# A change to a kernel

A Trainium2 kernel in Tile. Each change is traced through the code before it is run; then its result is given, and at the end why.

## The inputs

From the reference program:

~~~python
D_MODEL = 1024
BATCH = 1
SEQ = 512
DEPTH = 2
CTX_LEN = 256
GRID_W = 64
HEAD_DIM = 64
N_MIXERS = 4
GROUP_WIDTH = D_MODEL // N_MIXERS
MIX_WIDTH = N_MIXERS * GROUP_WIDTH
N_MOD = 9
D_FF = 2816
SWA_HEADS = GROUP_WIDTH // HEAD_DIM
SWA_KV_HEADS = 2
SWA_WINDOW = 128
SWA_BLOCK = 128
SSD_HEADS = GROUP_WIDTH // HEAD_DIM
SSD_HEAD_DIM = HEAD_DIM
SSD_INNER = SSD_HEADS * SSD_HEAD_DIM
SSD_STATE = 128
SSD_BC_GROUPS = 2
SSD_CONV = 5
SSD_CHUNK = 128
SSD_CONV_CH = SSD_INNER + 2 * SSD_BC_GROUPS * SSD_STATE
DT_MIN = 0.001
DT_MAX = 0.1
GQA_HEADS = GROUP_WIDTH // HEAD_DIM
GQA_KV_HEADS = 2
GQA_BLOCK = 128
NA_HEADS = GROUP_WIDTH // HEAD_DIM
NA_ROWS = 8
NA_COLS = 16
ROPE_BASE = 10000.0
EPS = 1e-5
ALPHA = (2 * DEPTH) ** 0.25
BETA = (8 * DEPTH) ** -0.25
IN_WIDTH = sum(IN_SPLITS)
kernel_name = 'hybrid_parallel_group_diffusion_block'
_drawn_inputs = setup_inputs
def setup_inputs(seed: int = 0) -> dict:
    key = jax.random.key(seed)
    ks = jax.random.split(key, 24)
    f32 = jnp.float32
    D = D_MODEL
    L = DEPTH
    def nrm(k, shape, std):
        return jax.random.normal(k, shape, f32) * std
    dt0 = jnp.exp(jax.random.uniform(ks[16], (L, 2, SSD_HEADS), f32)
                  * (math.log(DT_MAX) - math.log(DT_MIN)) + math.log(DT_MIN))
    return {
        'x': nrm(ks[0], (BATCH, SEQ, D), 1.0),
        'c': nrm(ks[1], (BATCH, D), 1.0),
        'ctx': nrm(ks[2], (BATCH, CTX_LEN, D), 1.0),
        'c_ctx': nrm(ks[3], (D,), 1.0),
        'ada_w': nrm(ks[4], (L, D, N_MOD * D), 0.5 * D ** -0.5),
        'ada_b': nrm(ks[5], (L, N_MOD * D), 0.01),
        'ln_g': 1.0 + nrm(ks[6], (L, 3, D), 0.05),
        'ln_b': nrm(ks[7], (L, 3, D), 0.01),
        'ffn1_w_in': nrm(ks[8], (L, D, 2 * D_FF), D ** -0.5),
        'ffn1_w_out': nrm(ks[9], (L, D_FF, D), BETA * D_FF ** -0.5),
        'mix_w_in': nrm(ks[10], (L, D, IN_WIDTH), D ** -0.5),
        'mix_w_out': nrm(ks[11], (L, MIX_WIDTH, D), BETA * MIX_WIDTH ** -0.5),
        'mix_norm_g': 1.0 + nrm(ks[12], (L, MIX_WIDTH), 0.05),
        'swa_sink': nrm(ks[13], (L, SWA_HEADS), 1.0),
        'ssd_conv_w': nrm(ks[14], (L, SSD_CONV, 1, SSD_CONV_CH), SSD_CONV ** -0.5),
        'ssd_conv_b': nrm(ks[15], (L, SSD_CONV_CH), 0.01),
        'ssd_dt_bias': dt0 + jnp.log(-jnp.expm1(-dt0)),
        'ssd_A_log': jnp.log(jax.random.uniform(ks[17], (L, 2, SSD_HEADS), f32, 1.0, 16.0)),
        'ssd_D': 1.0 + nrm(ks[18], (L, SSD_HEADS), 0.1),
        'gqa_q_norm': 1.0 + nrm(ks[19], (L, HEAD_DIM), 0.05),
        'gqa_k_norm': 1.0 + nrm(ks[20], (L, HEAD_DIM), 0.05),
        'na_rpb': nrm(ks[21], (L, NA_HEADS, 2 * NA_ROWS - 1, 2 * NA_COLS - 1), 0.2),
        'ffn2_w_in': nrm(ks[22], (L, D, 2 * D_FF), D ** -0.5),
        'ffn2_w_out': nrm(ks[23], (L, D_FF, D), BETA * D_FF ** -0.5),
    }
def setup_inputs(seed=0):
    import zlib
    import numpy as np
    out = dict(_drawn_inputs(seed))
    spreads = {}
    factors = {'ada_b': 6.643,
     'mix_norm_g': 7.451,
     'swa_sink': 8.0,
     'ssd_conv_b': 8.0,
     'ssd_D': 8.0,
     'gqa_q_norm': 8.0,
     'gqa_k_norm': 8.0,
     'na_rpb': 8.0}
    for name, (base, spread) in spreads.items():
        noise = np.random.default_rng([zlib.crc32(name.encode()), seed]).standard_normal(out[name].shape)
        drawn = base * np.exp(spread * noise) if base else spread * noise
        out[name] = jnp.asarray(drawn.astype(out[name].dtype))
    for name, factor in factors.items():
        out[name] = (out[name] * factor).astype(out[name].dtype)
    return out
~~~

## The kernel

This version passes the check below. Parts that the changes do not touch are left out, as marked.

~~~python
from contextlib import ExitStack
from functools import partial
from itertools import chain, repeat
import numpy as np
import concourse.bass as bass
import concourse.tile as tile
from concourse import mybir
from concourse._compat import with_exitstack
F32 = mybir.dt.float32
F32R = mybir.dt.float32r
I32 = mybir.dt.int32
AF = mybir.ActivationFunctionType
ALU = mybir.AluOpType
AX = mybir.AxisListType
PSUM = bass.MemoryType.PSUM
P = 128
D = 1024
KD = D // P
NX = 512
NCTX = 256
NT = NX + NCTX
XT = (0, 1, 2, 3)
CT = (4, 5)
DEPTH = 2
DFF = 2816
NF = DFF // P
EPS = 1e-5
ALPHA = (2 * DEPTH) ** 0.25
NEG = -1e30
C_A, C_Z, C_XBC, C_C, C_D, C_BDT = 0, 512, 768, 1536, 2048, 2816
K_COS, K_SIN, K_SWA = 0, 256, 768
K_U, K_L, K_GT, K_LT = 1664, 1792, 1920, 2048
K_DT = 2176
K_N = 2184
BY_SUM = (0, 4, 1, 5, 2, 6, 3, 7)
K_ID, K_SEL = K_N, K_N + P
GATES = (2, 5, 8)
N_SLOTS = 2 * len(GATES)
K_ALL = K_SEL + 4 * N_SLOTS
M_IN, M_0, M_3 = 0, 384, 640
M_N = 896
def _constants():
# ... lines 43 to 68 left out
    qc = np.tile(np.arange(16), 8)[:, None]
    for off, b, chunks in ((M_IN, 1, (0, 1, 2)), (M_0, 0, (0, 1)), (M_3, 3, (2, 3))):
        for n, ch in enumerate(chunks):
            kc = 16 * ch + np.tile(np.arange(16), 8)[None]
# ... lines 73 to 76 left out
def bcast(ap, n):
    s = list(ap.shape)
    return ap.unsqueeze(len(s)).to_broadcast(s + [n])
def bcast1(ap, n):
    s = list(ap.shape)
    return ap.unsqueeze(1).to_broadcast([s[0], n] + s[1:])
def weave(*gs):
    gs = [iter(g) for g in gs]
    while gs:
        for g in list(gs):
            try:
                yield next(g)
            except StopIteration:
                gs.remove(g)
def side_by_side(a, na, b, nb):
    i = j = 0
    while i < na or j < nb:
        if j >= nb or (i < na and i * nb <= j * na):
            next(a, None)
            i += 1
        else:
            next(b, None)
            j += 1
    for g in (a, b):
        for _ in g:
            raise AssertionError("more steps than told")
class Block:
    def __init__(self, ctx, tc, t, out):
        self.ctx, self.tc, self.nc, self.t, self.out = ctx, tc, tc.nc, t, out
        self.n = 0
        self.side = None
        pool = lambda name, **kw: ctx.enter_context(tc.tile_pool(name=name, **kw))
        self.keep = pool("keep", bufs=1)
        self.wp = pool("wp", bufs=3)
        act = pool("act", bufs=1)
        self.act = (self.sb(act, [KD, NT], "acth", F32R), self.sb(act, [KD, NT], "actl", F32R))
        self.p2 = pool("p2", bufs=2, space=PSUM)
        self.p1 = pool("p1", bufs=2, space=PSUM)
        self.pp = pool("pp", bufs=2, space=PSUM)
    def name(self, s):
        self.n += 1
        return f"{s}_{self.n}"
    def sb(self, pool, shape, tag, dt=F32, **kw):
        return pool.tile([P] + list(shape), dt, tag=tag, name=self.name(tag), **kw)
    def ps1(self):
        return self.p1.tile([P, 512], F32, tag="ps1", name=self.name("ps1"))
    def psp(self):
        return self.pp.tile([P, 512], F32, tag="psp", name=self.name("psp"))
    def ps2(self):
        return self.p2.tile([P, 2, 512], F32, tag="ps2", name=self.name("ps2"))
    def pool(self, name, **kw):
        kw.setdefault("bufs", 1)
        return self.tc.tile_pool(name=self.name(name), reuse_waits="tile", **kw)
# ... lines 130 to 132 left out
        raw = self.sb(self.small, [512], "tmp", bufs=2)[:, :P]
# ... lines 134 to 161 left out
    def constants(self):
        nc, t, keep = self.nc, self.t, self.keep
        self.ada_bT.append(self.turned([t["ada_b"].rearrange("l (n c) -> l n c", c=P)[1]], "adabT1"))
        self.ones = self.sb(keep, [P], "ones")
        nc.vector.memset(self.ones, 1.0)
        self.zero = self.sb(keep, [1], "zero")
        nc.vector.memset(self.zero, 0.0)
        ln = self.turned([t["ln_g"].rearrange("l i (k c) -> (l i k) c", c=P),
                          t["ln_b"].rearrange("l i (k c) -> (l i k) c", c=P)], "lnT")
        self.ln_gT = ln[:, 0:48].rearrange("p (l i k) -> p l i k", l=2, i=3)
        self.ln_bT = ln[:, 48:96].rearrange("p (l i k) -> p l i k", l=2, i=3)
        sm = self.turned([t["mix_norm_g"].rearrange("l (k c) -> (l k) c", c=P),
                          t["ssd_conv_w"].rearrange("l w o (k c) -> (l w o k) c", c=P),
                          t["ssd_conv_b"].rearrange("l (k c) -> (l k) c", c=P)], "smT")
        self.normT = sm[:, 0:16].rearrange("p (l k) -> p l k", l=2)
        self.convwT = sm[:, 16:76].rearrange("p (l w k) -> p l w k", l=2, w=5)
        self.convbT = sm[:, 76:88].rearrange("p (l k) -> p l k", l=2)
        def spread(name, pat, n, tag):
            v = self.sb(keep, [n], tag)
            nc.sync.dma_start(v, t[name].rearrange(pat).unsqueeze(0).to_broadcast([P, n]))
            return v
        self.dtb = spread("ssd_dt_bias", "l d h -> (l d h)", 16, "dtb").rearrange("p (l e) -> p l e", l=2)
        self.A = spread("ssd_A_log", "l d h -> (l d h)", 16, "Aneg")
        nc.scalar.activation(self.A, self.A, AF.Exp)
        nc.vector.tensor_scalar_mul(self.A, self.A, -1.0)
        self.A = self.A.rearrange("p (l e) -> p l e", l=2)
        dd = spread("ssd_D", "l h -> (l h)", 8, "ssdd").rearrange("p (l k a) -> p l k a", l=2, k=2)
        self.Dp = self.sb(keep, [2, 2], "Dp")
        for a_ in range(2):
            nc.vector.tensor_copy(self.Dp[64 * a_:64 * a_ + 64], dd[64 * a_:64 * a_ + 64, :, :, a_])
        self.sink = spread("swa_sink", "l h -> (l h)", 8, "sink").rearrange("p (l h) -> p l h", l=2)
        self.nsink = self.sb(keep, [2, 4], "nsink")
        nc.vector.tensor_scalar_mul(self.nsink, self.sink, -1.0)
    def ada_batch(self, l, ns, pool, at_once=()):
        nc, t = self.nc, self.t
        gates = ns[0] // 2 in GATES
        slots = [2 * GATES.index(n // 2) + n % 2 for n in ns] if gates else range(len(ns))
        state = {}
        def chunk(i, hf):
            if i == 0 and hf == 0:
                state["ps"] = self.ps1()
            ps = state["ps"]
            c0 = 2 * (N_SLOTS - 1 - slots[i])
            at = 4 * hf
            for j in range(len(at_once[i][hf]) if at_once else 2):
                w = at_once[i][hf][j] if at_once else self.sb(pool, [2, 512], "araw")
                kk, at = at, at + w.shape[1]
                nc.sync.dma_start(w, t["ada_w"][l, kk * P:at * P, ns[i] * 512:(ns[i] + 1) * 512]
                                  .rearrange("(k p) c -> p k c", p=P))
                for k in range(kk, at):
                    g = k % 4
                    nc.tensor.matmul(ps[32 * g:32 * g + 32, :], lhsT=self.cs[:, k, c0:c0 + 32], rhs=w[:, k - kk, :],
                                     start=i == 0 and k < 4, stop=i == len(ns) - 1 and k >= 4)
            if hf and i == len(ns) - 1:
                place(ps)
        def place(ps):
            rows = self.sb(pool, [512], "arow", bufs=1)
            nc.scalar.copy(rows, ps)
            p2 = self.ps1()
            if gates:
                for n, s in zip(ns, slots):
                    nc.sync.dma_start(rows[16 + s:17 + s, :], t["ada_b"][l:l + 1, n * 512:(n + 1) * 512])
                m = 2 * N_SLOTS
                nc.tensor.matmul(p2[:m, :], lhsT=self.sel[:, m:], rhs=rows, start=True, stop=True)
                nc.vector.tensor_copy(rows[:m], p2[:m, :])
                for n, s in zip(ns, slots):
                    nc.sync.dma_start(self.mrow[l, n // 6, :, n % 2 * 512:(n % 2 + 1) * 512], rows[2 * s:2 * s + 2])
                return
            m = 2 * len(ns)
            for j in range(4):
                nc.tensor.matmul(p2[:, m * j:m * j + m], lhsT=rows[:, j * P:(j + 1) * P], rhs=self.sel[:, :m],
                                 start=True, stop=True)
            src = p2[:, :4 * m].rearrange("p (j n s) -> p n j s", j=4, s=2)
            for i, n in enumerate(ns):
                k0 = 4 * (n % 2)
                nc.vector.tensor_tensor(self.mT[:, l, n // 2, k0:k0 + 4, :], src[:, i],
                                        bcast(self.ada_bT[l][:, 4 * n:4 * n + 4], 2), op=ALU.add)
        return [partial(chunk, i, hf) for i in range(len(ns)) for hf in range(2)]
    def mod_affine(self, l, i, halves=((0, KD),), into=None):
        nc = self.nc
        nl, m = (l + 1, 0) if i == 2 else (l, 3 * (i + 1))
        gs, bs = into or (self.sb(self.keep, [2, KD], tag, bufs=2) for tag in ("affg", "affb"))
        for lo, hi in halves:
            g, b = gs[:, :, lo:hi], bs[:, :, lo:hi]
            sh, sc = (self.mT[:, nl, m + j, lo:hi].rearrange("p k s -> p s k") for j in (0, 1))
            nc.vector.tensor_scalar(g, sc, 1.0, None, op0=ALU.add)
            if i < 0:
                nc.vector.tensor_copy(b, sh)
            else:
                nc.vector.tensor_tensor(b, g, bcast1(self.ln_bT[:, l, i, lo:hi], 2), op=ALU.mult)
                nc.vector.tensor_tensor(b, b, sh, op=ALU.add)
                nc.vector.tensor_tensor(g, g, bcast1(self.ln_gT[:, l, i, lo:hi], 2), op=ALU.mult)
        return gs, bs
    def weights(self, src, shape):
        a, b = shape
        raw = self.sb(self.wp, [1024], "wraw", bufs=2)[:, :a * b].rearrange("p (a b) -> p a b", a=a)
        self.nc.sync.dma_start(raw, src)
        n = min(a, 512 // b)
        return [w for i in range(0, a, n) for w in self.split_slot(raw[:, i:i + n])]
    def split_slot(self, raw, slot=None):
        _, a, b = raw.shape
        h, lo = (z[:, :a * b].rearrange("p (a b) -> p a b", a=a) for z in slot or (
            self.sb(self.wp, [512], x, F32R, bufs=6) for x in ("wh", "wl")))
        self.nc.scalar.copy(h, raw)
        self.nc.vector.tensor_tensor(lo, raw, h.bitcast(F32), op=ALU.subtract)
        return [(h[:, i], lo[:, i]) for i in range(a)]
    def mm3(self, out, a, b, start, stop):
        mm = self.nc.tensor.matmul
        mm(out, lhsT=a[0], rhs=b[0], start=start, stop=False)
        mm(out, lhsT=a[0], rhs=b[1], start=False, stop=False)
        return mm(out, lhsT=a[1], rhs=b[0], start=False, stop=stop)
    def xk(self, k, lo, hi):
        return self.act[0][:, k, lo:hi], self.act[1][:, k, lo:hi]
    def open_res(self):
        self.res_cm = self.pool("res")
        p = self.res_cm.__enter__()
        self.res = [self.sb(p, [D], f"res{i}") for i in range(6)]
    def close_res(self):
        self.res_cm.__exit__(None, None, None)
    def load_streams(self, tiles):
        t = self.t
        for i in tiles:
            src = t["x"][0, i * P:(i + 1) * P] if i < 4 else t["ctx"][0, (i - 4) * P:(i - 3) * P]
            self.nc.sync.dma_start(self.res[i], src)
    def scale_input(self):
        for r in self.res:
            self.nc.vector.tensor_scalar(r, r, ALPHA, None, op0=ALU.mult)
            yield
    def spill_res(self, n):
        for _ in self.behind:
            pass
        self.away = self.tc.dram_tile([n, P, D], F32, name=self.name("away"))
        for i in range(n):
            self.nc.sync.dma_start(self.away[i], self.res[i])
    def fetch_res(self, n):
        for i in range(n):
            self.nc.sync.dma_start(self.res[i], self.away[i])
    def new_sums(self, pool, tiles):
        self.half = n = len(tiles) * P // 2
        self.y = [self.sb(pool, [2 * n], f"S{k}") for k in range(KD)]
    def turn(self, tiles, aff, ks=range(KD)):
        nc = self.nc
        s = 0 if tiles[0] < 4 else 1
        n = len(tiles) * P
        lo = tiles[0] * P
        g, b = aff
        for k in ks:
            ps = self.ps1()
            for i, t in enumerate(tiles):
                nc.tensor.transpose(ps[:, i * P:(i + 1) * P], self.res[t][:, k * P:(k + 1) * P], self.ident)
            y = self.y[k][:, lo:lo + n]
            nc.scalar.activation(y, ps[:, :n], AF.Identity, scale=g[:, s, k:k + 1], bias=b[:, s, k:k + 1])
            h, l = self.xk(k, lo, lo + n)
            (nc.scalar.copy if k % 2 else nc.vector.tensor_copy)(h, y)
            nc.vector.tensor_tensor(l, y, h.bitcast(F32), op=ALU.subtract)
    def rsqrt(self, tmp, x, n, mul=1.0):
        nc = self.nc
        v, r, w = (self.sb(tmp, [12], f"rs{i}", bufs=2)[:, :n] for i in range(3))
        nc.vector.tensor_scalar(v, x, mul, EPS, op0=ALU.mult, op1=ALU.add)
        nc.vector.tensor_scalar(r.bitcast(I32), v.bitcast(I32), 1, None, op0=ALU.logical_shift_right)
        nc.vector.tensor_scalar(r.bitcast(I32), r.bitcast(I32), -1, 0x5F3759DF, op0=ALU.mult, op1=ALU.add)
        for _ in range(3):
            nc.vector.tensor_tensor(w, r, r, op=ALU.mult)
            nc.vector.scalar_tensor_tensor(w, w, -0.5, v, op0=ALU.mult, op1=ALU.mult)
            nc.vector.scalar_tensor_tensor(r, w, 1.5, r, op0=ALU.add, op1=ALU.mult)
        return r
    def stats(self, t, dh, tmp, gain=None):
        nc = self.nc
        z = self.res[t]
# ... lines 331 to 334 left out
        if dh == 0:
            return
        if gain or t % 2 == 0:
            self.mv = self.sb(tmp, [2, 2], "bnmv", bufs=2)
        mv = self.mv[:, 0 if gain else t % 2]
        nc.vector.bn_aggr(mv, st.rearrange("p a b -> p (a b)"))
        if gain and t == 3:
            nc.vector.scalar_tensor_tensor(z, z, mv[:, 0:1], gain[0], op0=ALU.subtract, op1=ALU.mult)
            r = self.rsqrt(tmp, mv[:, 1:2], 1)
            for lo, hi in ((0, 512), (512, D)):
                y = z[:, lo:hi]
                nc.vector.scalar_tensor_tensor(y, y, r, gain[1][:, lo:hi], op0=ALU.mult, op1=ALU.add)
                nc.sync.dma_start(self.out[0, t * P:(t + 1) * P, lo:hi], y)
            return
        if not gain and t % 2 == 0:
            return
        tiles = (t,) if gain else (t - 1, t)
        n = len(tiles)
        r = self.rsqrt(tmp, self.mv[:, :n, 1], n)
        m = self.sb(tmp, [2], "bnm", bufs=2)[:, :n]
        nc.vector.scalar_tensor_tensor(m, self.mv[:, :n, 0], -1.0, r, op0=ALU.mult, op1=ALU.mult)
        for i, u in enumerate(tiles):
            for lo, hi in ((0, 512), (512, D)) if gain else ((0, D),):
                y = self.res[u][:, lo:hi]
                nc.scalar.activation(y, y, AF.Identity, scale=r[:, i:i + 1], bias=m[:, i:i + 1])
                if gain:
                    engine = nc.vector if t == 2 and lo else nc.gpsimd
                    for x, op in zip(gain, (ALU.mult, ALU.add)):
                        engine.tensor_tensor(y, y, x[:, lo:hi], op=op)
                    nc.sync.dma_start(self.out[0, t * P:(t + 1) * P, lo:hi], y)
    def gain(self, l, i, tmp, tags):
        gb = [self.sb(tmp, [D], tag) for tag in tags]
        for x, name in zip(gb, ("ln_g", "ln_b")):
            self.nc.sync.dma_start(x, self.t[name][l, i].unsqueeze(0).to_broadcast([P, D]))
        return gb
    def rescale(self, l, i, tiles, tmp):
        nc = self.nc
        gb = self.gain(l, i, self.side or tmp, ("mrow0", "mrow1"))
        for x in gb:
            nc.scalar.mul(x, x, ALPHA)
        for t in tiles:
            for lo, hi in ((0, 512), (512, D)):
                for x, op in zip(gb, (ALU.mult, ALU.add)):
                    r = self.res[t][:, lo:hi]
                    nc.gpsimd.tensor_tensor(r, r, x[:, lo:hi], op=op)
            yield
    def add(self, t, dh, acc, mrow, tmp, norm, gain=None):
        nc = self.nc
        y = self.sb(tmp, [512], "tmp", bufs=2)
        nc.vector.tensor_tensor(y, acc, mrow[0 if t < 4 else 1][:, dh * 512:(dh + 1) * 512], op=ALU.mult)
        r = self.res[t][:, dh * 512:(dh + 1) * 512]
        nc.vector.tensor_tensor(r, r, y, op=ALU.add)
        if norm:
            self.stats(t, dh, tmp, gain)
    def branch_out(self, l, i, tiles, steps, a_of, w_of, mrow, tmp, todo=None):
        chunks = [k for s in steps for k in s]
        self.bn = {}
        norm = todo is not None
        for dh in range(2):
            lead = steps if not (norm and dh) else steps[:-3]
            acc = {}
            if lead:
                acc[0], acc[1] = self.psp(), self.psp()
                two = self.ps2(), self.ps2()
                for t in tiles[2:]:
                    acc[t] = two[t % 2][:, t // 2 - 1]
            for s in lead:
                w = w_of(s, dh)
                for j, k in enumerate(s):
                    for t in tiles:
                        self.mm3(acc[t], a_of(k, t), w[j], k == chunks[0], k == chunks[-1])
            if lead is steps:
                for t in tiles:
                    self.add(t, dh, acc[t], mrow, tmp, norm)
                continue
            w = {s: w_of(s, dh) for s in steps[-3:]}
            last = [(k, w[s][j]) for s in steps[-3:] for j, k in enumerate(s)]
            for t in tiles:
                for k, wk in last:
                    end = self.mm3(acc[t], a_of(k, t), wk, k == chunks[0], k == chunks[-1])
                    if k == chunks[-2]:
                        self.follow(todo, t - 2, end)
                self.add(t, dh, acc[t], mrow, tmp, norm)
            self.follow(todo, tiles[-1], end)
        if norm:
            self.behind = self.rescale(l, i, tiles, tmp)
            for _ in XT if len(tiles) == 6 else XT[:3]:
                next(self.behind)
    def follow(self, todo, upto, end):
        with self.tc.issue_after(end.ins):
            for t in [t for t in todo if t <= upto]:
                todo.pop(t)()
    def turns(self, aff, tmp, tiles):
        self.new_sums(tmp, tiles)
        first = XT if CT[0] in tiles else XT[:2]
        rest = tiles[len(first):]
        return {first[-1]: lambda: self.turn(first, aff), rest[-1]: lambda: self.turn(rest, aff, BY_SUM)}
    def mod_rows(self, l, which, pool, streams):
        rows = []
        for s in streams:
            r = self.sb(pool, [D], f"mrow{s}")
            self.nc.sync.dma_start(r, self.mrow[l, which, s].unsqueeze(0).to_broadcast([P, D]))
            rows.append(r)
        return rows
    def left(self, name):
        n = self.half
        if name in ("S2", "S3", "S4"):
            return [tuple(z[:, int(name[1]) - 2] for z in s) for s in self.S]
        k0, lo = {"A11": (0, 0), "A12": (4, 0), "S1": (0, n), "A21": (0, n), "A22": (4, n)}[name]
        return [self.xk(k0 + k, lo, lo + n) for k in range(4)]
    def sums(self, pool):
# ... lines 446 to 448 left out
        x = [z[:, i] for z in (self.sb(pool, [2, 512], "wrax", bufs=2)[:, :, :n] for _ in range(2)) for i in range(2)]
        sub = partial(nc.vector.tensor_tensor, op=ALU.subtract)
        def split(to, z):
            nc.scalar.copy(to[0], z)
            sub(to[1], z, to[0].bitcast(F32))
        for k in range(4):
            (a11, a21), (a12, a22) = ((y[:, :n], y[:, n:]) for y in (self.y[k], self.y[k + 4]))
            s3, s2 = (self.sb(pool, [512], "tmp", bufs=2)[:, :n] if k % 2 else self.sb(pool, [n], tag)
                      for tag in ("e1", "e2"))
            s4 = self.sb(pool, [n], "e0")
            nc.gpsimd.tensor_tensor(x[k], a21, a22, op=ALU.add)
            sub(s3, a11, a21)
            sub(s2, a22, s3)
# ... lines 462 to 467 left out
        for to, z in zip(self.left("A21"), x):
            split(to, z)
        yield
    def plain_weights(self, l, w_in, f, j):
        c0 = j * DFF + f * P
        return self.weights(w_in[l, :, c0:c0 + P].rearrange("(k p) c -> p k c", p=P), (KD, P))
    def ffn_weights(self, l, w_in, f, pool):
        nc = self.nc
        where, tag = ((self.wp, "wraw"), (pool, "wrax"))[f % 2]
        x, y = (self.sb(where, [2, 4, P], tag, bufs=2) for _ in range(2))
        w = {}
        for kk, raw in enumerate((x, y)):
            for j in range(2):
                c0 = j * DFF + f * P
                nc.sync.dma_start(raw[:, j], w_in[l, kk * 512:(kk + 1) * 512, c0:c0 + P]
                                  .rearrange("(k p) c -> p k c", p=P))
        tt = nc.gpsimd.tensor_tensor
        def put(name, src):
            w[name] = self.split_slot(src)
        put("B11", x[:, 0])
        tt(x[:, 1], y[:, 1], x[:, 1], op=ALU.subtract)
        tt(x[:, 0], x[:, 1], x[:, 0], op=ALU.add)
        put("B21", y[:, 0])
        put("T2", x[:, 0])
        put("B22", y[:, 1])
        put("T3", x[:, 1])
        tt(y[:, 0], y[:, 0], x[:, 0], op=ALU.subtract)
        put("T4", y[:, 0])
        last = tt(y[:, 1], y[:, 1], x[:, 0], op=ALU.subtract)
        put("T1", y[:, 1])
        return w, last
    def ffn(self, l, w_in, w_out, which, i, with_ctx, pool, after, parts, extra=None, final=False, early=()):
        nc = self.nc
        early = list(early)
        extra = extra or {}
        mrow = None
        tiles = XT + CT if with_ctx else XT
        n = self.half
        room = max(hi - lo for lo, hi in parts)
        add = partial(nc.vector.tensor_tensor, op=ALU.add)
        mult = partial(nc.vector.tensor_tensor, op=ALU.mult)
        def plain(gate_up, cols):
            for k in BY_SUM if cols[0] else range(KD):
                for out, w in gate_up:
                    self.mm3(out, w[k], self.xk(k, *cols), k == 0, k == KD - 1)
        def gated(z, g):
            nc.scalar.activation(g, z[0], AF.Silu)
            mult(g, z[1], g)
        def store(g, f, lo):
            gh, gl = gT[0][:, f - lo], gT[1][:, f - lo]
            nc.scalar.copy(gh, g)
            nc.vector.tensor_tensor(gl, g, gh.bitcast(F32), op=ALU.subtract)
        def first(late):
            load = lambda f, j: early.pop(0) if early else self.plain_weights(l, w_in, f, j)
            m = NX if with_ctx else n
            x, c = (0, m), (m, 2 * n)
            px = [self.ps2()[:, :, :m] for f in range(2)]
# ... lines 525 to 536 left out
            store(g, 0, 0)
            next(late)
            w.append(load(1, 1))
            g = self.sb(pool, [2 * n], "ffg")
# ... lines 541 to 543 left out
            gated(by_row(px[1]), g[:, :m])
            store(g, 1, 0)
            next(late)
            next(late)
        def product(out, w, a):
            for k, (wk, ak) in enumerate(zip(w, self.left(a))):
                self.mm3(out, wk, ak, k == 0, k == 3)
            return out
        def winograd(f, g, rest):
            w, last = self.ffn_weights(l, w_in, f, pool)
            if with_ctx or f > 3:
                with self.tc.issue_after(last.ins):
                    next(self.behind, None)
            p1 = self.sb(pool, [n], "e0")
            nc.scalar.copy(p1, product(self.psp()[:, :n], w["B11"], "A11"))
            u, c12 = (self.sb(pool, [n], t) for t in ("e1", "e2"))
            add(g[:, :n], product(self.psp()[:, :n], w["B21"], "A12"), p1)
            nc.scalar.activation(g[:, :n], g[:, :n], AF.Silu)
            one, two = self.ps2()[:, :, :n], self.ps2()[:, :, :n]
            add(u, product(one[:, 0], w["T2"], "S2"), p1)
            add(c12, product(two[:, 0], w["B22"], "S4"), u)
            for e in rest:
                e()
            add(u, product(one[:, 1], w["T3"], "S3"), u)
            add(p1, product(two[:, 1], w["T4"], "A22"), u)
            nc.scalar.activation(g[:, n:], p1, AF.Silu)
            p5 = product(self.psp()[:, :n], w["T1"], "S1")
            add(c12, p5, c12)
            add(u, p5, u)
            mult(g[:, :n], g[:, :n], c12)
            mult(g[:, n:], g[:, n:], u)
        for lo, hi in parts:
            gT = tuple(self.sb(pool, [room, 2 * n], x, F32R) for x in ("gTh", "gTl"))
            if lo == 0:
                first(self.sums(pool))
            for f in range(max(lo, 2), hi):
                todo = extra.get(f, ())
                for e in todo[:1]:
                    e()
                g = self.sb(pool, [2 * n], "ffg")
                winograd(f, g, todo[1:])
                store(g, f, lo)
            if lo == 0:
                for _ in self.behind:
                    pass
            if mrow is None:
                mrow = self.mod_rows(l, which, pool, (0, 1) if with_ctx else (0,))
            a_of = lambda f, t: tuple(g[:, f - lo, t * P:(t + 1) * P] for g in gT)
            if hi < NF:
                self.branch_out(
                    l, i, tiles, [(f, f + 1) for f in range(lo, hi, 2)], a_of,
                    lambda s, dh: self.weights(w_out[l, s[0] * P:(s[0] + 2) * P, dh * 512:(dh + 1) * 512]
                                               .rearrange("(j p) c -> p j c", p=P), (2, 512)),
# ... lines 597 to 599 left out
            self.bn = {}
            gain = self.gain(l, i, pool, ("mrow1", "mrow2")) if final else None
            w = []
            for f in range(lo, hi):
# ... lines 604 to 611 left out
            for t in tiles:
                if t % 3 == 0:
                    pair = self.ps2(), self.ps2()
                two = [self.psp(), self.psp()] if t % 3 == 2 else [x[:, t % 3] for x in pair]
                for dh in range(2):
                    for f in range(lo, hi):
                        end = self.mm3(two[dh], a_of(f, t), w[f - lo][dh], f == lo, f == hi - 1)
                        if dh and f == hi - 2:
                            self.follow(todo, t - 2, end)
                    self.add(t, dh, two[dh], mrow, pool, True, gain)
            self.follow(todo, tiles[-1], end)
            if not final:
                self.behind = self.rescale(l, i, tiles, pool)
                for _ in XT:
                    next(self.behind)
    def project_channels(self, l, c0, ctx, two=None):
        w = self.weights(self.t["mix_w_in"][l, :, c0:c0 + P].rearrange("(k p) c -> p k c", p=P), (KD, P))
        px = self.psp() if two is None else two[:, 0]
        for k in range(KD):
            self.mm3(px, w[k], self.xk(k, 0, NX), k == 0, k == KD - 1)
        pc = None
        if ctx:
            pc = self.psp() if two is None else two[:, 1]
            for k in range(KD):
                self.mm3(pc[:, :NCTX], w[k], self.xk(k, NX, NT), k == 0, k == KD - 1)
        return px, pc
    def to_tokens(self, src, lo, hi, ps):
        for t in range(lo, hi):
            self.nc.tensor.transpose(ps[:, (t - lo) * P:(t - lo + 1) * P], src[:, t * P:(t + 1) * P], self.ident)
        return ps[:, :(hi - lo) * P]
    def to_channels(self, src, dst, ps):
        n = src.shape[1]
        for t in range(n):
            self.nc.tensor.transpose(ps[:, t * P:(t + 1) * P], src[:, t], self.ident)
        self.nc.scalar.copy(dst, ps[:, :n * P])
    def rope(self, src, cos, sin, tmp):
        nc = self.nc
        t1 = self.sb(tmp, [4, 2, 64], "tC")
        t2 = self.sb(tmp, [4, 2, 64], "tA")
        nc.vector.tensor_tensor(t1, src, cos.unsqueeze(2).to_broadcast([P, 4, 2, 64]), op=ALU.mult)
        s5, o5, sn = (z.rearrange("p e (x f i) -> p e x f i", x=2, f=2)
                      for z in (src.rearrange("p t h d -> p (t h) d"), t2.rearrange("p t h d -> p (t h) d"), sin))
        for f in range(2):
            nc.vector.tensor_tensor(o5[:, :, :, f], s5[:, :, :, 1 - f], sn[:, :, :, f], op=ALU.mult)
        nc.vector.tensor_tensor(t1, t1, t2, op=ALU.add)
        return t1.rearrange("p t h d -> p t (h d)")
    def tables(self):
        r = lambda k, n: self.cst[:, k:k + 64 * n].rearrange("p (t d) -> p t d", t=n)
        return r(K_COS, 4), r(K_SIN, 8)
    def projections(self, l, chunks):
        due = None
        for i, (c0, ctx, take, then) in enumerate(chunks):
            y = take(*self.project_channels(l, c0, ctx))
            if due:
                due()
            due = then and partial(then, y)
            if i == len(chunks) - 1 and due:
                due()
            yield
    def column(self, tmp, px, pc):
        y = self.sb(tmp, [NT], "pcol", bufs=2)
        self.nc.scalar.copy(y[:, :NX], px)
        if pc is not None:
            self.nc.vector.tensor_copy(y[:, NX:], pc[:, :NCTX])
        return y
    def values(self, v, y):
        for lo, hi in ((0, 4), (4, 6)):
            ps = self.to_tokens(y, lo, hi, self.psp())
            self.nc.vector.tensor_copy(v[:, lo:hi], ps.rearrange("p (t c) -> p t c", c=P))
    def project_swa(self, last, qkv, tmp):
        qT, kT, v = qkv
        cos, sin = self.tables()
        def then(dst, y):
            two = self.ps2()
            ps = self.to_tokens(y, 0, 4, two[:, 0]).rearrange("p (t h d) -> p t h d", t=4, h=2)
            self.to_channels(self.rope(ps, cos, sin, tmp), dst[:, :NX], two[:, 1])
        def take(dst, px, pc):
            if pc is not None:
                self.nc.vector.tensor_copy(dst[:, NX:], pc[:, :NCTX])
            return self.column(tmp, px, None)
        for i, dst in enumerate((qT[:, 0], qT[:, 1], kT)):
            yield C_A + i * P, i == 2 or not last, partial(take, dst), partial(then, dst)
        yield C_A + 3 * P, True, partial(self.column, tmp), partial(self.values, v)
    def project_gqa(self, l, last, qkv, tmp):
        nc = self.nc
        qT, kT, v = qkv
        cos, sin = self.tables()
        def tables(gain):
            tc_, ts_ = (self.sb(tmp, [4 + 4 * i, 64], f"tab{i}") for i in range(2))
            nc.gpsimd.tensor_tensor(tc_, cos, bcast1(gain, 4), op=ALU.mult)
            g5 = gain.rearrange("p (x f i) -> p x f i", x=2, f=2)
            s5, t5 = (z.rearrange("p t (x f i) -> p t x f i", x=2, f=2) for z in (sin, ts_))
            for f in range(2):
                nc.gpsimd.tensor_tensor(t5[:, :, :, f], s5[:, :, :, f], bcast1(g5[:, :, 1 - f], 8), op=ALU.mult)
            return tc_, ts_
        def then(i, dst, ctx, y):
            gain = self.qn if i < 2 else self.kn
            if i in (0, 2):
                self.tabs = tables(gain)
            for lo, hi in ((0, 4), (4, 6)) if ctx else ((0, 4),):
                n = hi - lo
# ... lines 713 to 723 left out
                else:
                    nc.vector.tensor_tensor(z, z, bcast1(gain, 2 * n), op=ALU.mult)
                    z = z.rearrange("p (t h) d -> p t (h d)", h=2)
                self.to_channels(z, dst[:, lo * P:hi * P], two[:, 1])
        for i, dst in enumerate((qT[:, 0], qT[:, 1], kT)):
            ctx = i == 2 or not last
            yield C_C + i * P, ctx, partial(self.column, tmp), partial(then, i, dst, ctx)
        yield C_C + 3 * P, True, partial(self.column, tmp), partial(self.values, v)
    def project_na(self, last, qkv, tmp):
        nc = self.nc
        qT, kT, v = qkv
        def take(dst, px, pc):
            d = self.sb(tmp, [NT], "pcol", bufs=2) if dst is None else dst
            nc.scalar.copy(d[:, :NX].rearrange("p (b r c) -> p r b c", b=4, r=8),
                           px.rearrange("p (r b c) -> p r b c", b=4, r=8))
            if pc is not None:
                nc.vector.tensor_copy(d[:, NX:], pc[:, :NCTX])
            return d
        for n, dst in ((0, qT), (1, kT), (2, None)):
            for i in range(2):
                yield (C_D + (2 * n + i) * P, n > 0 or not last, partial(take, dst and dst[:, i]),
                       None if dst else partial(self.values, v[:, :, i * P:(i + 1) * P]))
    def project_dt(self, l, tmp):
        nc = self.nc
# ... lines 748 to 753 left out
        for lo, hi, copy in ((0, NX, nc.scalar.copy), (NX, NT, nc.vector.tensor_copy)):
# ... lines 755 to 797 left out
    def na_bias(self, l, pool, tmp):
        nc = self.nc
        T = self.sb(pool, [4, 384], "naT")
# ... lines 801 to 813 left out
    def move(self, to, src):
        self.nc.sync.dma_start(to.bitcast(F32), src.bitcast(F32))
    def split_keys(self, k, parts):
        hi, lo = parts[:2], parts[2:]
        self.nc.scalar.copy(hi[0], k)
        self.nc.vector.tensor_tensor(lo[0], k, hi[0].bitcast(F32), op=ALU.subtract)
        for z in (hi, lo):
            self.move(z[1][:64], z[0][64:])
            self.move(z[1][64:], z[0][64:])
            self.move(z[0][64:], z[0][:64])
        return (hi[0], lo[0]), (hi[1], lo[1])
    def split_queries(self, q, z, cuts, tmp):
        for i, (lo, hi) in enumerate(zip(cuts, cuts[1:])):
            c = slice(lo, hi)
            y = self.sb(tmp, [512], ("tA", "tB")[i % 2], F32R)[:, :hi - lo]
            self.nc.scalar.copy(z[0][:, c], q[:, c])
            self.nc.vector.tensor_tensor(y, q[:, c], z[0][:, c].bitcast(F32), op=ALU.subtract)
            self.move(z[1][64:, c], z[0][64:, c])
            self.move(z[0][64:, c], y[:64])
            self.move(z[1][:64, c], y[64:])
    def split_pair(self, q, k, at, last, out, pair, tmp):
        ks = self.split_keys(k, at[2:])
        yield
        self.split_queries(q, at[:2], (0, NX) if last else (0, NX, NT), tmp)
        out[pair] = at[:2], ks
        yield
# ... lines 840 to 844 left out
        def scores(at, lo, hi):
            for i, part in enumerate(k):
                nc.tensor.matmul(ps[:, at:at + hi - lo], lhsT=q, rhs=part[:, lo:hi], start=i == 0, stop=i == 1)
        def low(lo, hi, add, init):
            nc.vector.tensor_tensor_reduce(out=p[:, lo:hi], in0=ps[:, lo:hi], in1=add, scale=-0.125, scalar=init,
                                           op0=ALU.add, op1=ALU.min, accum_out=top)
# ... lines 851 to 938 left out
        for lo, hi in ((0, 4), (4, 6))[:1 if last else 2]:
# ... lines 940 to 951 left out
    def begin_group(self):
        self.gss = self.sb(self.keep, [12], "gss", bufs=2)
    def group_chunk(self, l, group, i, o, y, last, tmp):
        nc = self.nc
        nt = 4 if last else 6
        n = nt * P
        sq = self.sb(tmp, [NT], "P", bufs=3)[:, :n]
        nc.scalar.square(sq, o[:, :n])
        nc.gpsimd.tensor_scalar(y[:, i, :n], o[:, :n], self.normT[:, l, 2 * group + i:2 * group + i + 1], None,
                                op0=ALU.mult)
        ps = self.ps1()
        for t in range(nt):
            nc.tensor.matmul(ps[:, t:t + 1], lhsT=sq[:, t * P:(t + 1) * P], rhs=self.ones[:, 0:1], start=True, stop=True)
        nc.vector.tensor_copy(self.gss[:, 6 * i:6 * i + nt], ps[:, :nt])
# ... lines 966 to 973 left out
        for lo, hi in ((0, NX), (NX, NT))[:1 if last else 2]:
# ... lines 975 to 979 left out
    def place_group(self, group, y, last):
        n = NX if last else NT
        for i in range(2):
            h, lo = self.act[0][:, 2 * group + i, :n], self.act[1][:, 2 * group + i, :n]
            self.nc.scalar.copy(h, y[:, i, :n])
            self.nc.gpsimd.tensor_tensor(lo, y[:, i, :n], h.bitcast(F32), op=ALU.subtract)
# ... lines 986 to 1003 left out
    def ssd(self, l, last, tmp):
        nc = self.nc
        U, L, GT, LT = (self.cst[:, k:k + P] for k in (K_U, K_L, K_GT, K_LT))
# ... lines 1007 to 1041 left out
        def step(dst, src, ps, t, d):
            v = lambda x: x[:, d].rearrange("p (g r c) -> p g r c", g=2, r=2)
            if src is None:
                nc.vector.tensor_copy(v(dst), ps[:, :, d])
                return
            nc.vector.tensor_tensor(v(dst), v(src), bcast(dec[:, t, 4 * d:4 * d + 4].rearrange("p (g r) -> p g r", g=2), 64),
                                    op=ALU.mult)
            nc.vector.tensor_tensor(v(dst), v(dst), ps[:, :, d], op=ALU.add)
# ... lines 1050 to 1070 left out
        def chunk_out(t):
# ... lines 1072 to 1074 left out
            for d, m in ((0, GT), (1, LT)):
                x = self.sb(tmp, [4, P], f"ld{d}", bufs=1)
                nc.gpsimd.tensor_tensor(x, bcast(dtA[:, t, 4 * d:4 * d + 4], P), bcast1(m, 4), op=ALU.mult)
                ld.append(x)
            seg = self.ps1()
# ... lines 1080 to 1082 left out
            E = self.sb(tmp, [2, 2, P], "segE", bufs=1)
            nc.scalar.activation(E.rearrange("p g r c -> p (g r c)"), seg, AF.Exp)
            G = self.ps1()
# ... lines 1086 to 1121 left out
            nc.vector.tensor_tensor(yf, ec[:, lo:lo + 256], yd[:, :256], op=ALU.add)
            if len(first) == 2:
                nc.vector.tensor_tensor(yf, yf, ec[:, 256:], op=ALU.add)
            for pr in range(2):
# ... lines 1126 to 1128 left out
            nc.vector.tensor_tensor(z, z, y, op=ALU.mult)
        for t in XT if last else CT + XT:
            chunk_out(t)
            yield
    def finish_ssd(self, l, last, pool):
        self.begin_group()
        for i in range(2):
            self.group_chunk(l, 1, i, self.zs[:, i], self.zs, last, pool)
            yield
        self.end_group(self.zs, last, pool)
        yield
    def mixer(self, l, last):
        qkv = lambda pool, x, k, v: (self.sb(pool, [2, NT], x + "qT"), self.sb(pool, k, x + "kT"), self.sb(pool, v, x + "v"))
        with self.pool("mix") as mix:
            self.cst = self.sb(mix, [K_N], "cst")
            self.nc.sync.dma_start(self.cst, self.t["consts"][:, :K_N])
# ... lines 1145 to 1148 left out
            c = qkv(mix, "c", [NT], [6, P])
            with self.pool("ssd") as tmp:
                self.project_ssd(l, last, tmp, mix, mix)
                n = 7 if last else 9
                chunks = list(chain(self.project_swa(last, a, mix), self.project_gqa(l, last, c, mix)))
                side_by_side(self.ssd(l, last, tmp), n, chain(self.projections(l, chunks), repeat(None, 2)), 10)
            with self.pool("att") as att:
                d = qkv(att, "d", [2, NT], [6, 256])
                na = self.projections(l, list(self.project_na(last, d, mix)))
                for _ in range(2):
                    next(na)
                two = self.sb(att, [2, NT], "naT", F32R)
                ka = self.split_keys(a[1], [two[:, 0], two[:, 1]] + [self.sb(att, [NT], t, F32R) for t in ("naT0", "naT3")])
                za = self.sb(att, [2, NT], "aQ", F32R)
                za = za[:, 0], za[:, 1]
                def split_a(pair):
                    self.split_queries(a[0][:, pair], za, (0, 256, NX) if last else (0, 256, NX, NT), mix)
                    return za, ka
                def split_c():
                    at = [z[:, i] for i in range(4, 8) for z in self.act]
                    ks = self.split_keys(c[1], at[:4])
                    yield
                    for pair in range(2):
                        z = at[4 + 2 * pair:6 + 2 * pair]
                        self.split_queries(c[0][:, pair], z, (0, NX) if last else (0, NX, NT), mix)
                        cs[pair] = z, ks
                        yield
# ... lines 1176 to 1191 left out
                at = [z[:, i] for i in (6, 7) for z in self.act] + [two[:, 0], two[:, 1]]
                od = out("yf")
                side_by_side(self.attention(l, "d", d[2], ds.get, *od, last, bias, att, mix), n,
                             chain(repeat(None, 1), self.finish(l, "c", 2, *oc, last, att),
                                   self.split_pair(d[0][:, 1], d[1][:, 1], at, last, ds, 1, mix), repeat(None, 5)), 10)
                for _ in self.finish(l, "d", 3, *od, last, att):
                    pass
    def merge(self, l, last, tmp):
        tiles = XT if last else XT + CT
        mrow = self.mod_rows(l, 1, tmp, (0,) if last else (0, 1))
        self.branch_out(
            l, 1, tiles, [(k, k + 1) for k in range(0, KD, 2)],
            lambda k, t: self.xk(k, t * P, (t + 1) * P),
            lambda s, dh: self.weights(self.t["mix_w_out"][l, s[0] * P:(s[0] + 2) * P, dh * 512:(dh + 1) * 512]
                                       .rearrange("(j p) c -> p j c", p=P), (2, 512)),
            mrow, tmp, self.turns(self.mod_affine(l, 1), tmp, tiles))
@with_exitstack
def tile_diffusion_block(ctx: ExitStack, tc: tile.TileContext, t, out):
    b = Block(ctx, tc, t, out)
    b.open_res()
    layers(b, t)
    b.close_res()
def layers(b, t):
    x_parts = ((0, 6), (6, 12), (12, 18), (18, 22))
    c_parts = ((0, 4), (4, 8), (8, 12), (12, 16), (16, 18), (18, 22))
    with b.pool("ff") as fp, b.pool("ada", bufs=2) as ap:
# ... lines 1218 to 1221 left out
        for e in b.ada_batch(0, (0, 2), ap, ((w[0:2], w[2:4]), (w[4:6], w[6:8]))):
            e()
        b.new_sums(fp, XT + CT)
        b.load_streams(XT)
        aff = b.mod_affine(0, -1, ((0, 4),))
        b.turn(XT, aff, range(4))
        early = [b.plain_weights(0, t["ffn1_w_in"], 0, j) for j in range(2)]
        w = [([b.sb(fp, [4, 512], x)], y) for x, y in (("gTh", [two("mrow0"), two("mrow1")]),
                                                       ("gTl", [two("wrax", bufs=2) for _ in range(2)]))]
        for i, e in enumerate(b.ada_batch(0, (1, 3), ap, w)):
            if i == 2:
                early.append(b.plain_weights(0, t["ffn1_w_in"], 1, 0))
            e()
        b.load_streams(CT)
        b.mod_affine(0, -1, ((4, 8),), aff)
        b.turn(XT, aff, range(4, 8))
        b.turn(CT, aff, BY_SUM)
        b.constants()
        b.behind = b.scale_input()
        ada = {}
        steps = [e for ns in ((4, 5), (6, 7, 8, 9), (10, 11, 16, 17), (12, 13, 14, 15)) for e in b.ada_batch(0, ns, ap)]
        for j, e in enumerate(steps):
            ada.setdefault(2 + j // 2 if j < 4 else 4 + (j - 4) * 18 // 24, []).append(e)
        b.ffn(0, t["ffn1_w_in"], t["ffn1_w_out"], 0, 0, True, fp, lambda: b.mod_affine(0, 0), c_parts, ada,
              early=early)
        b.spill_res(6)
    b.close_res()
    b.mixer(0, False)
    b.open_res()
    b.fetch_res(6)
    with b.pool("ff") as fp:
        side = ExitStack()
        b.side = side.enter_context(b.pool("gain"))
        b.merge(0, False, fp)
        def aside():
            side.close()
            ap = side.enter_context(b.pool("ada", bufs=2))
            steps = [e for ns in ((0, 1, 2, 3), (6, 7, 8, 9), (12, 13, 14, 15), (4, 5, 10, 11, 16, 17))
                     for e in b.ada_batch(1, ns, ap)]
            for n, e in enumerate(steps):
                ada.setdefault(4 + n // 2, []).append(e)
        def after():
            side.close()
            b.side = side.enter_context(b.pool("gain"))
            return b.mod_affine(0, 2)
        ada = {3: [aside]}
        b.ffn(0, t["ffn2_w_in"], t["ffn2_w_out"], 2, 2, True, fp, after, c_parts, ada)
        def after():
            side.close()
            b.side = None
            return b.mod_affine(1, 0)
        b.ffn(1, t["ffn1_w_in"], t["ffn1_w_out"], 0, 0, True, fp, after, c_parts)
        b.spill_res(4)
    b.close_res()
    b.mixer(1, True)
    b.open_res()
    b.fetch_res(4)
    with b.pool("ff") as fp:
        b.merge(1, True, fp)
        b.ffn(1, t["ffn2_w_in"], t["ffn2_w_out"], 2, 2, False, fp, None, x_parts, final=True)
_INS = ['x', 'c', 'ctx', 'c_ctx', 'ada_w', 'ada_b', 'ln_g', 'ln_b', 'ffn1_w_in', 'ffn1_w_out', 'mix_w_in',
# ... lines 1283 to 1289 left out
    def heads(q):
        return q.reshape(q.shape[:2] + (2, 2, 64)).transpose(0, 1, 3, 2, 4).reshape(q.shape)
# ... lines 1292 to 1297 left out
def kernel(**inputs):
# ... lines 1299 to 1302 left out
    for name, a in arrays_of(inputs).items():
        arrays[f"in_{name}_dram"] = a
        t[name] = nc.dram_tensor(f"in_{name}_dram", a.shape, mybir.dt.from_np(a.dtype), kind="ExternalInput").ap()
    out = nc.dram_tensor("out_0_dram", (1, NX, D), F32, kind="ExternalOutput").ap()
    with tile.TileContext(nc) as tc:
        tile_diffusion_block(tc, t, out)
    r = _run(nc, [arrays], core_ids=[0])
    return r.results[0]["out_0_dram"]
~~~

## The check

Each version is built for the chip and then run in the instruction-level simulator with its race detector on. The run must end, and the outputs must be finite and agree with the reference within bounds. A version can fail by a data race, a semaphore race, a deadlock, NaN or inf, wrong values, a read of memory that it has not written, or a refusal by the build. The simulator fills memory that was never written with NaN and refuses most reads of bytes that still belong to an earlier tile. Tile gives a tile its slot at its first write; tiles of one tag take their slots in the order in which the code first writes them, while other ready work may be reordered; a deadlock over slots is found when the kernel is built.

## Change 1, to the kernel above

~~~diff
--- before.py
+++ after.py
@@ -283,13 +283,11 @@
         for i in tiles:
             src = t["x"][0, i * P:(i + 1) * P] if i < 4 else t["ctx"][0, (i - 4) * P:(i - 3) * P]
             self.nc.sync.dma_start(self.res[i], src)
-    def scale_input(self):
+    def scale_input(self, pool, tiles):
         for r in self.res:
             self.nc.vector.tensor_scalar(r, r, ALPHA, None, op0=ALU.mult)
             yield
     def spill_res(self, n):
-        for _ in self.behind:
-            pass
         self.away = self.tc.dram_tile([n, P, D], F32, name=self.name("away"))
         for i in range(n):
             self.nc.sync.dma_start(self.away[i], self.res[i])
@@ -367,16 +365,16 @@
         for x, name in zip(gb, ("ln_g", "ln_b")):
             self.nc.sync.dma_start(x, self.t[name][l, i].unsqueeze(0).to_broadcast([P, D]))
         return gb
-    def rescale(self, l, i, tiles, tmp):
-        nc = self.nc
-        gb = self.gain(l, i, self.side or tmp, ("mrow0", "mrow1"))
+    def rescale(self, l, i, tmp, tiles=XT + CT, tags=("mrow0", "mrow1")):
+        nc = self.nc
+        gb = self.gain(l, i, self.side or tmp, tags)
         for x in gb:
             nc.scalar.mul(x, x, ALPHA)
-        for t in tiles:
-            for lo, hi in ((0, 512), (512, D)):
+        for lo, hi in ((0, 512), (512, D)):
+            for t in tiles:
                 for x, op in zip(gb, (ALU.mult, ALU.add)):
                     r = self.res[t][:, lo:hi]
-                    nc.gpsimd.tensor_tensor(r, r, x[:, lo:hi], op=op)
+                    nc.vector.tensor_tensor(r, r, x[:, lo:hi], op=op)
             yield
     def add(self, t, dh, acc, mrow, tmp, norm, gain=None):
         nc = self.nc
@@ -417,9 +415,7 @@
                 self.add(t, dh, acc[t], mrow, tmp, norm)
             self.follow(todo, tiles[-1], end)
         if norm:
-            self.behind = self.rescale(l, i, tiles, tmp)
-            for _ in XT if len(tiles) == 6 else XT[:3]:
-                next(self.behind)
+            self.behind = partial(self.rescale, l, i)
     def follow(self, todo, upto, end):
         with self.tc.issue_after(end.ins):
             for t in [t for t in todo if t <= upto]:
@@ -493,9 +489,9 @@
         put("T3", x[:, 1])
         tt(y[:, 0], y[:, 0], x[:, 0], op=ALU.subtract)
         put("T4", y[:, 0])
-        last = tt(y[:, 1], y[:, 1], x[:, 0], op=ALU.subtract)
+        tt(y[:, 1], y[:, 1], x[:, 0], op=ALU.subtract)
         put("T1", y[:, 1])
-        return w, last
+        return w
     def ffn(self, l, w_in, w_out, which, i, with_ctx, pool, after, parts, extra=None, final=False, early=()):
         nc = self.nc
         early = list(early)
@@ -550,10 +546,7 @@
                 self.mm3(out, wk, ak, k == 0, k == 3)
             return out
         def winograd(f, g, rest):
-            w, last = self.ffn_weights(l, w_in, f, pool)
-            if with_ctx or f > 3:
-                with self.tc.issue_after(last.ins):
-                    next(self.behind, None)
+            w = self.ffn_weights(l, w_in, f, pool)
             p1 = self.sb(pool, [n], "e0")
             nc.scalar.copy(p1, product(self.psp()[:, :n], w["B11"], "A11"))
             u, c12 = (self.sb(pool, [n], t) for t in ("e1", "e2"))
@@ -584,7 +577,7 @@
                 winograd(f, g, todo[1:])
                 store(g, f, lo)
             if lo == 0:
-                for _ in self.behind:
+                for _ in self.behind(pool, tiles):
                     pass
             if mrow is None:
                 mrow = self.mod_rows(l, which, pool, (0, 1) if with_ctx else (0,))
@@ -621,9 +614,7 @@
                     self.add(t, dh, two[dh], mrow, pool, True, gain)
             self.follow(todo, tiles[-1], end)
             if not final:
-                self.behind = self.rescale(l, i, tiles, pool)
-                for _ in XT:
-                    next(self.behind)
+                self.behind = partial(self.rescale, l, i)
     def project_channels(self, l, c0, ctx, two=None):
         w = self.weights(self.t["mix_w_in"][l, :, c0:c0 + P].rearrange("(k p) c -> p k c", p=P), (KD, P))
         px = self.psp() if two is None else two[:, 0]
@@ -1198,6 +1189,8 @@
                     pass
     def merge(self, l, last, tmp):
         tiles = XT if last else XT + CT
+        for _ in self.behind(tmp, tiles, ("mrow1", "mrow2") if last else ("mrow0", "mrow1")):
+            pass
         mrow = self.mod_rows(l, 1, tmp, (0,) if last else (0, 1))
         self.branch_out(
             l, 1, tiles, [(k, k + 1) for k in range(0, KD, 2)],
@@ -1237,7 +1230,7 @@
         b.turn(XT, aff, range(4, 8))
         b.turn(CT, aff, BY_SUM)
         b.constants()
-        b.behind = b.scale_input()
+        b.behind = b.scale_input
         ada = {}
         steps = [e for ns in ((4, 5), (6, 7, 8, 9), (10, 11, 16, 17), (12, 13, 14, 15)) for e in b.ada_batch(0, ns, ap)]
         for j, e in enumerate(steps):
@@ -1264,7 +1257,7 @@
             side.close()
             b.side = side.enter_context(b.pool("gain"))
             return b.mod_affine(0, 2)
-        ada = {3: [aside]}
+        ada = {4: [aside]}
         b.ffn(0, t["ffn2_w_in"], t["ffn2_w_out"], 2, 2, True, fp, after, c_parts, ada)
         def after():
             side.close()
~~~

### Trace

1. The hunks in order.
- `scale_input(self, pool, tiles)`: new signature, same body over `self.res`. `spill_res` loses its drain of `self.behind`.
- `rescale`: takes `tmp, tiles, tags`; halves outside, tiles inside, two yields; GpSimd becomes VectorE. Touches `res[t]` and two [P, 1024] gain tiles in `self.side or tmp`.
- `branch_out`: `self.behind` becomes a `partial`; nothing is rescaled on the spot.
- `ffn_weights` returns only `w`.
- `winograd` no longer steps `self.behind`.
- `ffn`, `lo == 0`: runs `self.behind(pool, tiles)` whole.
- `ffn` end: `partial` in place of four steps.
- `merge`: runs `self.behind` first, tags `mrow1, mrow2` when `last`, else `mrow0, mrow1`.
- `layers`: `b.behind` is the bound method; `aside` moves from f=3 to f=4.

2. Is every rescale run once, after its norm and before the next `add` to `res`?
- ffn(0, i=0): `scale_input(pool, tiles)` at the end of part (0,4), before the first `branch_out`. The input `turn` calls are traced earlier. It sets rescale(0,0).
- `spill_res(6)` stores normalised, unscaled rows; `fetch_res(6)` returns them; merge(0) applies rescale(0,0) to 6 tiles, then `branch_out` sets rescale(0,1).
- ffn(0, i=2) applies rescale(0,1) at `lo == 0`, sets rescale(0,2). ffn(1, i=0) applies it, sets rescale(1,0).
- `spill_res(4)`, `fetch_res(4)`; merge(1) has `tiles = XT`, so rescale(1,0) touches `res[0..3]`, the four fetched tiles, and not the unwritten `res[4]`, `res[5]`.
- The final ffn applies rescale(1,1) on `XT`.
In each ffn with an `after`, the `self.follow` calls trace the turns that read unscaled `res` before any rescale. Six calls, one per pending scale; the arithmetic is unchanged.

3. Do the call signatures match? `partial(self.rescale, l, i)` with `(pool, tiles)` binds `tmp, tiles`; with `(tmp, tiles, tags)` it binds all three. `scale_input` is called only with two arguments, since the first ffn replaces it before merge. Lines 597 to 599 and 604 to 611 of `ffn` are left out; no printed line still iterates `self.behind` uncalled.

4. Are the new VectorE operands legal? `r = res[t][:, lo:hi]` and `x[:, lo:hi]` are fp32 SBUF, [128, 512], both starting at partition 0. The Trainium skill, "VectorE: DVE Perf Modes", ties the two-input hang to inputs starting in different quadrants, and warns that a same-engine read after write needs a semaphore. Both start in quadrant 0. The mult then add on `r` is a read after write on a pool tile outside any critical section, so Tile places that wait.

5. What waits leave with the removed blocks? `issue_after(last.ins)` only added NoSync queue edges on GpSimd. The drain in `spill_res` only traced work; the spill DMAs still follow the `stats` activations through the `res` tiles. Nothing for data order is lost.

6. Which pool holds the gains on each call? `gb = self.gain(l, i, self.side or tmp, tags)`.
- merge(0): `b.side` is the first "gain" pool, open. Tags `mrow0, mrow1` there, while `mod_rows` uses `tmp`. Separate pools.
- ffn(0, i=2): part (0,4) runs f = 2, 3, then the rescale. With `aside` at f=3, `side.close()` would precede it; with `ada = {4: [aside]}` the close comes in part (4,8), after the rescale is fully traced. The pool is open when used.
- ffn(1, i=0): `after` opened a second "gain" pool, closed only by the next `after` at the end of this ffn. Open at `lo == 0`.
- merge(1) and the final ffn: `b.side = None`, so `fp`.

7. Does moving `aside` to f=4 lose or reorder ada steps? At f=4, `todo = extra.get(f, ())` is the list `[aside]` itself. `todo[:1]` is a copy holding `aside`. `aside` builds (4+4+4+6)×2 = 36 steps; n = 0, 1 do `ada.setdefault(4 + n // 2, []).append(e)` on key 4, which exists, so the same list becomes `[aside, e0, e1]`. `todo[1:]` is evaluated afterwards in `winograd(f, g, todo[1:])` and gives `[e0, e1]`, run in `for e in rest`. At f=5: e2 first, e3 in `rest`. At f=21: n = 34, 35. All 36 run in order, provided the loop reaches f=21; the last part (18,22) goes through the same `for f` loop.

8. Does e0 running inside `rest` break PSUM slots? e0 does `state["ps"] = self.ps1()` in pool p1, bufs=2; `winograd` uses only `psp` and `ps2`. The first batch has 8 steps, e7 at f=7 calls `place` with a second `ps1`. Two live at most. The `turn` calls that use `ps1` from merge(0) were traced before the ffn. No third live tile.

9. Can tag slots in `fp` deadlock in layer 1's last block (bufs=1 for the `mrow` tags)?
- merge(1): gains take `mrow1`, `mrow2`; readers are the rescale ops, which need only `fetch_res`. `mod_rows(l, 1, tmp, (0,))` takes `mrow0`, a different tag.
- Final ffn, `lo == 0`: default tags. The new `mrow0` waits for merge's `mrow0`, whose readers are merge's `add` calls, all traced before. The new `mrow1` waits for the merge gain, done.
- `mod_rows` then takes `mrow0` after rescale(1,1) reads it; rescale needs only the turns, not any `add` of this ffn.
- `final` gain takes `mrow1, mrow2`, both released; `mrow0` stays with the gate.
Each release depends only on earlier-traced work, so no cycle forms.

10. Space. The last `fp` already had `mrow0`, `mrow1`, `mrow2`, each [P, 1024] fp32, 4 KiB. The "gain" pool keeps two tags, 8 KiB, and closes before "ada" opens. The first "ff" pool loses its rescale tiles. In the middle `fp` all rescales use `side`, and rescale(1,0) leaves it. No pool grows.

11. Weighing. No fault is found. The riskiest new access is rescale(0,1) writing gain tiles in the first "gain" pool late in ffn(0, i=2); `ada = {4: [aside]}` closes it by placing `side.close()` after that call, and the aliased `todo` list keeps e0 and e1. Next is rescale(1,0) after a four-tile fetch, closed by `tiles = XT if last`. The residual risk lies in the left-out lines of `ffn`. The version is expected to build, run and match the reference.

Verdict before the run: it passes the check (chance of passing: 88 in 100).

### Result

The version passed the check. It also gave the right result on a Trainium2 chip.

## Why change 1 passed

A near version read memory that it had not written, or went out of bounds:

~~~text
RuntimeError: Attempt to read data for sbuf tensor res4_4630_23894 (id: 3426) accessed memory that's potentially conflicting with
  - akT_4343_22821 (line 120, id: 3266)
~~~

From that version to this one:

~~~diff
--- before.py
+++ after.py
@@ -284,5 +284,5 @@
             src = t["x"][0, i * P:(i + 1) * P] if i < 4 else t["ctx"][0, (i - 4) * P:(i - 3) * P]
             self.nc.sync.dma_start(self.res[i], src)
-    def scale_input(self, pool):
+    def scale_input(self, pool, tiles):
         for r in self.res:
             self.nc.vector.tensor_scalar(r, r, ALPHA, None, op0=ALU.mult)
@@ -366,5 +366,5 @@
             self.nc.sync.dma_start(x, self.t[name][l, i].unsqueeze(0).to_broadcast([P, D]))
         return gb
-    def rescale(self, l, i, tiles, tmp, tags=("mrow0", "mrow1")):
+    def rescale(self, l, i, tmp, tiles=XT + CT, tags=("mrow0", "mrow1")):
         nc = self.nc
         gb = self.gain(l, i, self.side or tmp, tags)
@@ -416,5 +416,5 @@
             self.follow(todo, tiles[-1], end)
         if norm:
-            self.behind = partial(self.rescale, l, i, tiles)
+            self.behind = partial(self.rescale, l, i)
     def follow(self, todo, upto, end):
         with self.tc.issue_after(end.ins):
@@ -578,5 +578,5 @@
                 store(g, f, lo)
             if lo == 0:
-                for _ in self.behind(pool):
+                for _ in self.behind(pool, tiles):
                     pass
             if mrow is None:
@@ -615,5 +615,5 @@
             self.follow(todo, tiles[-1], end)
             if not final:
-                self.behind = partial(self.rescale, l, i, tiles)
+                self.behind = partial(self.rescale, l, i)
     def project_channels(self, l, c0, ctx, two=None):
         w = self.weights(self.t["mix_w_in"][l, :, c0:c0 + P].rearrange("(k p) c -> p k c", p=P), (KD, P))
@@ -1190,5 +1190,5 @@
     def merge(self, l, last, tmp):
         tiles = XT if last else XT + CT
-        for _ in self.behind(tmp, tags=("mrow1", "mrow2") if last else ("mrow0", "mrow1")):
+        for _ in self.behind(tmp, tiles, ("mrow1", "mrow2") if last else ("mrow0", "mrow1")):
             pass
         mrow = self.mod_rows(l, 1, tmp, (0,) if last else (0, 1))
~~~

The weakest place is the rescale that now runs after a spill and fetch. In layer 1 `b.spill_res(4)`, `b.close_res()`, `b.open_res()` and `b.fetch_res(4)` leave six new `res` tiles, of which only `res[0]` to `res[3]` are written. The pending rescale(1,0) was set by an ffn with `with_ctx` true, whose `tiles` is `XT + CT`, six tiles.

The near version bound that list early, `partial(self.rescale, l, i, tiles)`, so merge(1) ran `tensor_tensor(r, r, ...)` on `res[4]`, which nothing had written. The message names `res4_4630_23894`, in conflict with `akT_4343_22821`, a key tile of a mixer that held those bytes before. The message does not name the reader, but the only `res` tiles opened after a mixer are those of the second and third `open_res`; the second is followed by `fetch_res(6)`, which writes all six, and after the third the only printed code that touches `res[4]` is the rescale in merge(1).

The rule comes from the check and the message: most reads of bytes still belonging to an earlier tile are refused, and this one was. The base kernel was protected because `spill_res` drained `self.behind` while all six tiles were live.

This version binds only `partial(self.rescale, l, i)`, and `merge` passes its own list in `self.behind(tmp, tiles, ...)` with `tiles = XT if last else XT + CT`. Rescale(1,0) touches the four fetched tiles only. The separate chip run also gave the right result.

The trace in hindsight. Step 2 decided it: rescale(1,0) touches `res[0..3]` and not the unwritten `res[4]`, `res[5]`. Step 11 ranked this second, behind `aside`; the near run shows it was a live risk.

Step 10's "The first "ff" pool loses its rescale tiles" is true of the tiles but frees no space: tags `mrow0` and `mrow1` stay there through `mod_rows`. Step 8 holds as worded, as do the counts 36, n = 34, 35 at f=21, and six calls, which are `scale_input` and five rescales. Step 11 is wrong to put rescale(0,1) "late in ffn(0, i=2)": it runs at the end of the first of that ffn's six parts, as step 6 says.

Steps 3 and 6 rested on left-out `ffn` lines, step 6 for the place where `after` is called; the pass settles those doubts.

To carry over. When work on buffers is deferred past a spill and fetch, check that the tile list it uses at the point of the call matches the tiles that were fetched, not the list captured when it was deferred.
